# First feed-forward pair: when the token sums are formed, and which buffer holds the gate scratch

A Trainium2 kernel in Tile, reviewed for correctness before it was run.

## The reference

~~~python
import jax, jax.numpy as jnp
from jax import lax
import numpy as np
D_MODEL = 1024
BATCH = 1
SEQ = 1024
DEPTH = 1
GDN_HEADS = 4
GDN_DK = 128
GDN_DV = 128
CONV_K = 4
GLA_HEADS = 4
GLA_DK = 64
GLA_DV = 128
GLA_RANK = 16
GLA_NORMALIZER = 16.0
CHUNK = 64
D_FF = 2816
ALPHA = (2.0 * DEPTH) ** 0.25
INIT_BETA = (8.0 * DEPTH) ** -0.25
LN_EPS = 1e-5
RMS_EPS = 1e-6
GDN_QK_W = GDN_HEADS * GDN_DK
GDN_V_W = GDN_HEADS * GDN_DV
GLA_QK_W = GLA_HEADS * GLA_DK
GLA_V_W = GLA_HEADS * GLA_DV
MIX_W = GDN_V_W + GLA_V_W
CONV_CH = 2 * GDN_QK_W + GDN_V_W
PROJ_SPLITS = (CONV_CH, GDN_V_W, GDN_HEADS, GDN_HEADS, GLA_QK_W, GLA_QK_W, GLA_V_W, GLA_V_W, GLA_RANK)
PROJ_DIM = sum(PROJ_SPLITS)
kernel_name = "hybrid_gdn_gla_macaron_deepnorm"
def _split_points(sizes):
    pts, acc = [], 0
    for s in sizes[:-1]:
        acc += s
        pts.append(acc)
    return pts
def _layer_norm(x, g, b):
    xf = x.astype(jnp.float32)
    mu = jnp.mean(xf, -1, keepdims=True)
    var = jnp.mean(jnp.square(xf - mu), -1, keepdims=True)
    return ((xf - mu) * lax.rsqrt(var + LN_EPS) * g + b).astype(x.dtype)
def _swiglu(x, w_gate, w_up, w_down):
    return (jax.nn.silu(x @ w_gate) * (x @ w_up)) @ w_down
def _causal_conv(x, w):
    return lax.conv_general_dilated(
        x, w[:, None, :].astype(x.dtype), window_strides=(1,), padding=((CONV_K - 1, 0),),
        dimension_numbers=("NWC", "WIO", "NWC"), feature_group_count=x.shape[-1])
def _l2norm(x):
    return x * lax.rsqrt(jnp.sum(jnp.square(x), -1, keepdims=True) + RMS_EPS)
def _gated_rmsnorm(o, gate, w):
    o = o * lax.rsqrt(jnp.mean(jnp.square(o), -1, keepdims=True) + RMS_EPS) * w
    return o * jax.nn.silu(gate)
def _to_chunks(t):
    b, l, h, d = t.shape
    return t.reshape(b, l // CHUNK, CHUNK, h, d).transpose(0, 3, 1, 2, 4)
def _scalars_to_chunks(t):
    b, l, h = t.shape
    return t.reshape(b, l // CHUNK, CHUNK, h).transpose(0, 3, 1, 2)
def _from_scan(o):
    n, b, h, c, d = o.shape
    return o.transpose(1, 0, 3, 2, 4).reshape(b, n * c, h, d)
def _gated_delta_rule(q, k, v, beta, g):
    dv = v.shape[-1]
    q = q * (GDN_DK ** -0.5)
    G = jnp.cumsum(g, axis=-1)
    causal = jnp.tril(jnp.ones((CHUNK, CHUNK), bool))
    strict = jnp.tril(jnp.ones((CHUNK, CHUNK), bool), -1)
    decay = jnp.exp(jnp.where(causal, G[..., :, None] - G[..., None, :], -jnp.inf))
    kk = jnp.einsum("bhncd,bhnsd->bhncs", k, k)
    a_low = jnp.where(strict, beta[..., None] * kk * decay, 0.0)
    eye = jnp.eye(CHUNK, dtype=q.dtype)
    rhs = jnp.concatenate([v * beta[..., None], k * (beta * jnp.exp(G))[..., None]], -1)
    sol = lax.linalg.triangular_solve(a_low + eye, rhs, left_side=True, lower=True,
                                      unit_diagonal=True)
    u, w = sol[..., :dv], sol[..., dv:]
    qk = jnp.einsum("bhncd,bhnsd->bhncs", q, k) * decay
    q_dec = q * jnp.exp(G)[..., None]
    k_dec = k * jnp.exp(G[..., -1:] - G)[..., None]
    g_last = jnp.exp(G[..., -1])
    def step(S, xs):
        u_c, w_c, qk_c, qd_c, kd_c, gl_c = xs
        v_new = u_c - jnp.einsum("bhcd,bhde->bhce", w_c, S)
        o = jnp.einsum("bhcd,bhde->bhce", qd_c, S) + jnp.einsum("bhcs,bhse->bhce", qk_c, v_new)
        S = S * gl_c[..., None, None] + jnp.einsum("bhcd,bhce->bhde", kd_c, v_new)
        return S, o
    xs = tuple(jnp.moveaxis(t, 2, 0) for t in (u, w, qk, q_dec, k_dec, g_last))
    b, h = q.shape[0], q.shape[1]
    S0 = jnp.zeros((b, h, GDN_DK, dv), q.dtype)
    _, o = lax.scan(step, S0, xs)
    return _from_scan(o)
def _gla(q, k, v, logg):
    dv = v.shape[-1]
    q = q * (GLA_DK ** -0.5)
    bcum = jnp.cumsum(logg, axis=-2)
    causal = jnp.tril(jnp.ones((CHUNK, CHUNK), bool))[..., None]
    def step(S, xs):
        q_c, k_c, v_c, b_c = xs
        diff = b_c[:, :, :, None, :] - b_c[:, :, None, :, :]
        dec = jnp.exp(jnp.where(causal, diff, -jnp.inf))
        att = jnp.einsum("bhik,bhjk,bhijk->bhij", q_c, k_c, dec)
        o = jnp.einsum("bhik,bhkv->bhiv", q_c * jnp.exp(b_c), S) + jnp.einsum("bhij,bhjv->bhiv", att, v_c)
        b_last = b_c[:, :, -1]
        S = S * jnp.exp(b_last)[..., None] + jnp.einsum(
            "bhjk,bhjv->bhkv", k_c * jnp.exp(b_last[:, :, None] - b_c), v_c)
        return S, o
    xs = tuple(jnp.moveaxis(t, 2, 0) for t in (q, k, v, bcum))
    b, h = q.shape[0], q.shape[1]
    S0 = jnp.zeros((b, h, GLA_DK, dv), q.dtype)
    _, o = lax.scan(step, S0, xs)
    return _from_scan(o)
def _token_mixer(h, w_in, conv_w, a_log, dt_bias, gdn_norm_w, w_gk, b_gk, gla_norm_w, w_out):
    bsz, l, _ = h.shape
    f32 = jnp.float32
    proj = h @ w_in
    qkv_a, z_a, beta_a, dec_a, q_b, k_b, v_b, g_b, lr_b = jnp.split(proj, _split_points(PROJ_SPLITS), -1)
    qkv = jax.nn.silu(_causal_conv(qkv_a, conv_w)).astype(f32)
    q_a, k_a, v_a = jnp.split(qkv, [GDN_QK_W, 2 * GDN_QK_W], -1)
    q_a = _l2norm(q_a.reshape(bsz, l, GDN_HEADS, GDN_DK))
    k_a = _l2norm(k_a.reshape(bsz, l, GDN_HEADS, GDN_DK))
    v_a = v_a.reshape(bsz, l, GDN_HEADS, GDN_DV)
    beta = jax.nn.sigmoid(beta_a.astype(f32))
    g = -jnp.exp(a_log.astype(f32)) * jax.nn.softplus(dec_a.astype(f32) + dt_bias.astype(f32))
    o_a = _gated_delta_rule(_to_chunks(q_a), _to_chunks(k_a), _to_chunks(v_a),
                            _scalars_to_chunks(beta), _scalars_to_chunks(g))
    o_a = _gated_rmsnorm(o_a, z_a.astype(f32).reshape(bsz, l, GDN_HEADS, GDN_DV),
                         gdn_norm_w.astype(f32)).reshape(bsz, l, GDN_V_W)
    logg = jax.nn.log_sigmoid((lr_b @ w_gk + b_gk).astype(f32)) / GLA_NORMALIZER
    q_b = q_b.astype(f32).reshape(bsz, l, GLA_HEADS, GLA_DK)
    k_b = k_b.astype(f32).reshape(bsz, l, GLA_HEADS, GLA_DK)
    v_b = v_b.astype(f32).reshape(bsz, l, GLA_HEADS, GLA_DV)
    logg = logg.reshape(bsz, l, GLA_HEADS, GLA_DK)
    o_b = _gla(_to_chunks(q_b), _to_chunks(k_b), _to_chunks(v_b), _to_chunks(logg))
    o_b = _gated_rmsnorm(o_b, g_b.astype(f32).reshape(bsz, l, GLA_HEADS, GLA_DV),
                         gla_norm_w.astype(f32)).reshape(bsz, l, GLA_V_W)
    mix = jnp.concatenate([o_a, o_b], -1).astype(h.dtype)
    return mix @ w_out
def setup_inputs(seed: int = 0) -> dict:
    key = jax.random.key(seed)
    ks = jax.random.split(key, 24)
    nrm = lambda k, shape, s: jax.random.normal(k, shape, jnp.float32) * s
    x = jax.random.normal(ks[0], (BATCH, SEQ, D_MODEL), jnp.float32)
    col_scale = jnp.concatenate([
        jnp.ones((2 * GDN_QK_W,)), jnp.full((GDN_V_W,), INIT_BETA), jnp.ones((GDN_V_W + 2 * GDN_HEADS,)),
        jnp.ones((2 * GLA_QK_W,)), jnp.full((GLA_V_W,), INIT_BETA), jnp.ones((GLA_V_W + GLA_RANK,))])
    w_in = nrm(ks[1], (DEPTH, D_MODEL, PROJ_DIM), D_MODEL ** -0.5) * col_scale
    conv_w = nrm(ks[2], (DEPTH, CONV_K, CONV_CH), CONV_K ** -0.5)
    a_log = jnp.log(jax.random.uniform(ks[3], (DEPTH, GDN_HEADS), jnp.float32, 1.0, 16.0))
    dt = jnp.exp(jax.random.uniform(ks[4], (DEPTH, GDN_HEADS), jnp.float32, np.log(1e-3), np.log(1e-1)))
    dt_bias = dt + jnp.log(-jnp.expm1(-dt))
    gdn_norm_w = 1.0 + nrm(ks[5], (DEPTH, GDN_DV), 0.02)
    w_gk = nrm(ks[6], (DEPTH, GLA_RANK, GLA_QK_W), GLA_RANK ** -0.5)
    b_gk = nrm(ks[7], (DEPTH, GLA_QK_W), 0.1)
    gla_norm_w = 1.0 + nrm(ks[8], (DEPTH, GLA_DV), 0.02)
    w_out = nrm(ks[9], (DEPTH, MIX_W, D_MODEL), MIX_W ** -0.5 * INIT_BETA)
    def ffn(k):
        k1, k2, k3 = jax.random.split(k, 3)
        return (nrm(k1, (DEPTH, D_MODEL, D_FF), D_MODEL ** -0.5),
                nrm(k2, (DEPTH, D_MODEL, D_FF), D_MODEL ** -0.5 * INIT_BETA),
                nrm(k3, (DEPTH, D_FF, D_MODEL), D_FF ** -0.5 * INIT_BETA))
    f1g, f1u, f1d = ffn(ks[10])
    f2g, f2u, f2d = ffn(ks[11])
    ln = lambda kg, kb: (1.0 + nrm(kg, (DEPTH, D_MODEL), 0.02), nrm(kb, (DEPTH, D_MODEL), 0.02))
    ln1_g, ln1_b = ln(ks[12], ks[13])
    ln2_g, ln2_b = ln(ks[14], ks[15])
    ln3_g, ln3_b = ln(ks[16], ks[17])
    return {"x": x,
            "ffn1_w_gate": f1g, "ffn1_w_up": f1u, "ffn1_w_down": f1d, "ln1_g": ln1_g, "ln1_b": ln1_b,
            "w_in": w_in, "conv_w": conv_w, "a_log": a_log, "dt_bias": dt_bias, "gdn_norm_w": gdn_norm_w,
            "w_gk": w_gk, "b_gk": b_gk, "gla_norm_w": gla_norm_w, "w_out": w_out,
            "ln2_g": ln2_g, "ln2_b": ln2_b,
            "ffn2_w_gate": f2g, "ffn2_w_up": f2u, "ffn2_w_down": f2d, "ln3_g": ln3_g, "ln3_b": ln3_b}
def reference(x, ffn1_w_gate, ffn1_w_up, ffn1_w_down, ln1_g, ln1_b,
              w_in, conv_w, a_log, dt_bias, gdn_norm_w, w_gk, b_gk, gla_norm_w, w_out,
              ln2_g, ln2_b, ffn2_w_gate, ffn2_w_up, ffn2_w_down, ln3_g, ln3_b):
    for i in range(DEPTH):
        x = _layer_norm(ALPHA * x + 0.5 * _swiglu(x, ffn1_w_gate[i], ffn1_w_up[i], ffn1_w_down[i]),
                        ln1_g[i], ln1_b[i])
        mix = _token_mixer(x, w_in[i], conv_w[i], a_log[i], dt_bias[i], gdn_norm_w[i],
                           w_gk[i], b_gk[i], gla_norm_w[i], w_out[i])
        x = _layer_norm(ALPHA * x + mix, ln2_g[i], ln2_b[i])
        x = _layer_norm(ALPHA * x + 0.5 * _swiglu(x, ffn2_w_gate[i], ffn2_w_up[i], ffn2_w_down[i]),
                        ln3_g[i], ln3_b[i])
    return x
_first_inputs = setup_inputs
def setup_inputs(seed=0):
    import zlib
    import numpy as np
    out = dict(_first_inputs(seed))
    spreads = {}
    factors = {'gdn_norm_w': 29.799,
     'w_gk': 2.699,
     'b_gk': 6.253,
     'gla_norm_w': 31.676,
     'ln2_g': 7.93,
     'ln2_b': 7.904,
     'ln3_g': 8.177,
     'ln3_b': 8.213}
    for name, (base, spread) in spreads.items():
        noise = np.random.default_rng([zlib.crc32(name.encode()), seed]).standard_normal(out[name].shape)
        drawn = base * np.exp(spread * noise) if base else spread * noise
        out[name] = __import__('jax').numpy.asarray(drawn.astype(out[name].dtype))
    for name, factor in factors.items():
        out[name] = (out[name] * factor).astype(out[name].dtype)
    return out
_narrow_inputs = setup_inputs
def setup_inputs(seed=0):
    out = dict(_narrow_inputs(seed))
    wider = {'gdn_norm_w': 3.49, 'gla_norm_w': 3.49, 'ln3_g': 3.22, 'ln3_b': 3.22}
    for name, times in wider.items():
        mean = out[name].mean()
        out[name] = (mean + times * (out[name] - mean)).astype(out[name].dtype)
    return out
_drawn_inputs = setup_inputs
def setup_inputs(seed=0):
    import zlib
    import numpy as np
    out = dict(_drawn_inputs(seed))
    spreads = {}
    factors = {}
    for name, (base, spread) in spreads.items():
        noise = np.random.default_rng([zlib.crc32(name.encode()), seed]).standard_normal(out[name].shape)
        drawn = base * np.exp(spread * noise) if base else spread * noise
        out[name] = __import__('jax').numpy.asarray(drawn.astype(out[name].dtype))
    for name, factor in factors.items():
        out[name] = (out[name] * factor).astype(out[name].dtype)
    return out
~~~

## The kernel before

This version passed the check below.

Parts that the change does not touch are left out, as marked.

~~~python
from contextlib import ExitStack
import numpy as np
import concourse.bass as bass
import concourse.bacc as bacc
import concourse.tile as tile
from concourse import mybir
from concourse.bass_utils import run_bass_kernel_spmd as _run
F32 = mybir.dt.float32
F32R = mybir.dt.float32r
U8 = mybir.dt.uint8
AF = mybir.ActivationFunctionType
ALU = mybir.AluOpType
AX = mybir.AxisListType.X
PSUM = bass.MemoryType.PSUM
P = 128
D = 1024
S = 1024
KB = 8
DFF = 2816
NF = DFF // P
HT = 512
NC = 4
HALVES = [slice(0, HT), slice(HT, D)]
ALPHA = 2.0 ** 0.25
LN_EPS = 1e-5 / ALPHA ** 2
RMS_EPS = 1e-6
BIG = 1.0e4
NH = 4
B0 = 16
LEVELS = (16,)
GLEVELS = (64, 32, 16, 8, 4, 2, 1)
C_ID, C_TRI, C_ONE, C_MP, C_MN, C_BD, C_E8 = 0, 128, 256, 384, 512, 640, 768
C_SEL = 768 + B0
C_END = C_SEL + 2
MASKW = P // 2 * len(GLEVELS)
BANKS = {"pa": 2, "pd": 3, "pm": 3}
BUFS = {"w": 6, "h": 3, "xf": 3, "wr": 7, "f": 4, "g": 6, "gs": 4, "sn": 4, "ev": 9, "raw": 1, "q": 1, "k": 2, "v": 1, "tt": 1, "z": 1, "on": 2, "am": 1, "pt": 1, "qd": 1, "vb": 1,
        "v0": 1, "v1": 1, "kd": 1, "mi": 1, "ui": 1, "wi": 2}
K1, K2 = 12, 8
PRODUCTS = (("P1", 0), ("P2", 1), ("P6", 0), ("P5", 1), ("P7", 0), ("P4", 0), ("P3", 1))
TURNS = "ggdgdgdgdgdgdudududduddudduu"
DEEP = 4
LAST = 4
AHEAD = 1
ORDER = (('L', 0), ('G', 0), ('G', 1), ('G', 2), ('G', 3), ('L', 1))
X0 = 6
EXTRA = ((12, 12, 24, 12, 48, 60), (0, 0, 0, 12, 72, 48))
PG = ((6, 11, 20, 26, 4, 4, 5, 7, 3, 6, 5, 1, 5), (9, 11, 20, 26, 6, 3, 4, 9, 3, 6, 3, 1, 6), (9, 11, 20, 26, 6, 4, 4, 7, 4, 6, 3, 1, 6), (9, 11, 20, 18, 6, 3, 2, 11, 3, 6, 6, 1, 6), (15, 11, 20, 26, 5, 4, 4, 7, 3, 6, 3, 1, 6), (8, 8, 20, 26, 6, 6, 4, 7, 4, 6, 3, 1, 6), (9, 11, 20, 26, 6, 1, 4, 9, 3, 5, 2, 1, 6), (9, 6, 20, 26, 6, 4, 2, 7, 3, 6, 3, 1, 6))
PL = ((10, 13, 5, 8, 5, 4), (13, 15, 5, 21, 5, 4), (10, 15, 5, 9, 4, 4), (23, 15, 5, 8, 5, 4))
PN = (42, 2, 27, 0)
# ... lines 51 to 70 left out
        out.append((p // (2 * b) == i // (2 * b)) & (p % (2 * b) < b))
    return np.concatenate(out, axis=1).astype(np.float32)
class Layer:
    def __init__(self, tc, ctx, a):
        self.tc, self.nc, self.a = tc, tc.nc, a
        pool = lambda name, bufs, **kw: ctx.enter_context(tc.tile_pool(name=name, bufs=bufs, **kw))
        self.cp = pool("cp", 1)
        self.xp = pool("xp", 1)
        self.wp = pool("wp", 1)
        self.sl = pool("sl", 1)
        self.dp = pool("dp", 1, space=bass.MemoryType.DRAM)
        self.ps = pool("ps", 1, space=PSUM)
        self.n = 0
        self.xh = [[None] * KB, [None] * KB]
        self.xl = [[None] * KB, [None] * KB]
        self.acc = [None] * KB
        self.mv = [None] * KB
        self.centred = {}
        self.accd = [self.dp.tile([P, D], F32, name=f"accd{c}", tag=f"accd{c}", bufs=1) for c in range(KB)]
        self.raw, self.sx = {}, {}
        self.x2d = {}
    def nm(self, s):
        self.n += 1
        return f"{s}_{self.n}"
    def bank(self, tag):
        return self.ps.tile([P, HT], F32, name=self.nm(tag), tag=tag, bufs=BANKS[tag])
    def wt(self, pool, shape, tag, bufs, dt=F32):
        return pool.tile([P] + shape, dt, name=self.nm(tag), tag=tag, bufs=bufs)
    def u(self, tag, pool=None):
        return self.wt(pool or self.mp, [HT], tag, BUFS[tag])
    def tiny(self, tag, w=NC):
        return self.wt(self.sp, [w], tag, 2)
    def phase(self, name, side=None):
        return self.tc.tile_pool(name=self.nm(name), bufs=1, reuse_waits="tile")
    def stage(self):
        self.staged = (self.staged + 1) % sum(BUFS[t] for t in ("gs", "sn", "ev"))
        n = self.staged
        for t in ("gs", "sn", "ev"):
            if n < BUFS[t]:
                return self.u(t, self.fx)
            n -= BUFS[t]
    def xtile(self, half, k):
        for x, t in ((self.xh, "xh"), (self.xl, "xl")):
            x[half][k] = self.wt(self.xp, [HT], f"{t}{half}{k}", 1, F32R)
        return self.xh[half][k], self.xl[half][k]
    def split(self, hi, lo, src):
        self.nc.scalar.copy(hi, src)
        self.nc.vector.tensor_tensor(lo, src, hi.bitcast(F32), ALU.subtract)
    def weight(self, src, pool=None, tag="w"):
        out = []
        for sl in HALVES:
            raw = self.u("wr", self.wp)
            self.nc.sync.dma_start(raw[:], src[:, sl])
            hi, lo = [self.wt(pool or self.wp, [HT], tag + t, BUFS[tag], F32R) for t in "hl"]
            self.split(hi[:], lo[:], raw[:])
            out.append((hi, lo))
        return out
    def constants(self, cp):
        nc = self.nc
        self.cst = cp.tile([P, C_END], F32, name="cst")
        self.ident = self.cst[:, C_ID:C_ID + P]
        self.lncol = cp.tile([P, 48], F32, name="lncol")
        self.msk = cp.tile([P, MASKW], U8, name="msk")
        self.small = cp.tile([P, 52], F32, name="small")
        self.rowb = cp.tile([P, 8], F32, name="rowb")
        self.wgk = cp.tile([P, 2 * P], F32, name="wgk")
    def load_constants(self):
        nc, a = self.nc, self.a
        nc.sync.dma_start(self.cst[:], a["cst"])
        nc.sync.dma_start(self.lncol[:], a["lncol"])
        for j in range(0, MASKW, HT):
            w = min(HT, MASKW - j)
            raw = self.u("wr", self.wp)
            nc.sync.dma_start(raw[:, 0:w], a["msk"][:, j:j + w])
            nc.scalar.copy(self.msk[:, j:j + w], raw[:, 0:w])
        nc.sync.dma_start(self.small[:], a["small"])
        nc.sync.dma_start(self.rowb[:], a["row"].partition_broadcast(P))
        nc.sync.dma_start(self.wgk[:], a["wgk"])
        nc.vector.tensor_scalar(self.small[:, 0:50], self.small[:, 0:50], 0.5, None, ALU.mult)
        nc.scalar.activation(self.rowb[:, 4:8], self.rowb[:, 4:8], AF.Exp)
    def load_x(self, half, k):
        h, l = self.xtile(half, k)
        raw = self.raw[half, k] = self.stage()
        self.nc.sync.dma_start(raw[:], self.a["xT"][half, k])
        self.split(h[:], l[:], raw[:])
        if half and k >= KB // 2:
            q = k - KB // 2
            self.token_sums(q, {(i, j): self.raw[i, 4 * j + q] for i in range(2) for j in range(2)})
    def spill(self, c, src):
        self.nc.sync.dma_start(self.accd[c][:], src)
    def load_acc(self, pool):
        for c in range(KB):
            self.acc[c] = self.wt(pool, [D], f"acc{c}", 1)
            self.nc.sync.dma_start(self.acc[c][:], self.accd[c][:])
    def add_out(self, t, c, d):
        self.nc.gpsimd.dma_start(self.accd[c][:, HALVES[d]], t[:], accum_op=ALU.add)
    def proj(self, w, half):
        nc = self.nc
        ps = self.bank("pa")
        xh, xl = self.xh[half], self.xl[half]
        for k in range(KB):
            yield 3
            hi, lo = w[k // 4]
            sl = slice(k % 4 * P, (k % 4 + 1) * P)
            nc.tensor.matmul(ps[:], hi[:, sl], xh[k][:], start=(k == 0), stop=False)
            nc.tensor.matmul(ps[:], hi[:, sl], xl[k][:], start=False, stop=(lo is None and k == KB - 1))
            if lo is not None:
                nc.tensor.matmul(ps[:], lo[:, sl], xh[k][:], start=False, stop=(k == KB - 1))
        return ps
    def down(self, hs, ws, half, scale, cs=range(4), sums=None, cuts=((0, HT), (HT, D)), ahead=1, out=False):
        nc = self.nc
        n = len(hs)
        units = [(c, d, cut) for d, cut in enumerate(cuts) for c in cs]
        while units:
            now, units = units[:ahead], units[ahead:]
            ahead = 1
            yield 3 * n * len(now)
            ps = [self.bank("pd")[:, 0:cut[1] - cut[0]] for c, d, cut in now]
            for part in (range(n - 1), range(n - 1, n)) if len(now) > 1 else (range(n),):
                for p, (c, d, cut) in zip(ps, now):
                    sl, ds = slice(c * P, (c + 1) * P), slice(cut[0] % HT, (cut[1] - 1) % HT + 1)
                    for i in part:
                        (hh, hl), (wh, wl) = hs[i], ws[i][cut[0] // HT]
                        nc.tensor.matmul(p, hh[:, sl], wh[:, ds], start=(i == 0), stop=False)
                        nc.tensor.matmul(p, hh[:, sl], wl[:, ds], start=False, stop=False)
                        nc.tensor.matmul(p, hl[:, sl], wh[:, ds], start=False, stop=(i == n - 1))
            for p, (c, d, cut) in zip(ps, now):
                if out == "first":
                    t = self.u("ev", self.fx)
                    nc.sync.dma_start(t[:], self.a["x"][4 * half + c][:, slice(*cut)])
                    nc.vector.scalar_tensor_tensor(t[:], p, scale / ALPHA, t[:], ALU.mult, ALU.add)
                    nc.sync.dma_start(self.accd[4 * half + c][:, slice(*cut)], t[:])
                    continue
                if out:
                    t = self.u("ev", self.fx)
                    nc.scalar.activation(t[:], p, AF.Copy, scale=scale / ALPHA)
                    self.add_out(t, 4 * half + c, d)
                    continue
                acc = self.acc[4 * half + c][:, slice(*cut)]
                nc.vector.scalar_tensor_tensor(acc, p, scale / ALPHA, acc, ALU.mult, ALU.add,
                                               accum_out=None if sums is None else sums[:, d:d + 1])
    def ln_norm(self, c):
        acc = self.acc[c]
        mv = self.ln_stats(c)
        self.nc.vector.tensor_scalar(acc[:], acc[:], mv[:, 0:1], mv[:, 3:4], ALU.subtract, ALU.mult)
    def ln_stats(self, c, cuts=2):
        nc = self.nc
        acc = self.acc[c]
        st = self.wt(self.sl, [4, 6], "st", 2)
        mv = self.wt(self.sl, [4], "mv", 3)
        w = D // cuts
        for j in range(cuts):
            nc.vector.bn_stats(st[:, j, :], acc[:, j * w:(j + 1) * w])
        nc.vector.bn_aggr(mv[:, 0:2], st[:, 0:cuts])
        nc.vector.tensor_scalar(mv[:, 2:3], mv[:, 1:2], LN_EPS, None, ALU.add)
        nc.gpsimd.tensor_tensor(mv[:, 3:4], mv[:, 2:3], self.mhalf[:, 0:1], ALU.pow)
        return mv
    def ln_row(self, i, d, tags="gb", bufs=1):
        out = []
        for j in range(2):
            t = self.wt(self.hp, [HT], tags[j], bufs)
            self.nc.sync.dma_start(t[:], self.a["lnrow"][2 * i + j, d * HT:(d + 1) * HT].partition_broadcast(P))
            out.append(t)
        return out
    def ln(self, i, half):
        nc = self.nc
        cs = range(4 * half, 4 * half + 4)
        for c in cs:
            self.ln_norm(c)
        self.pull(PN[2 * half])
        for k in range(KB):
            self.pull(PN[2 * half + 1])
            ps = self.bank("pd")
# ... lines 244 to 249 left out
            if i:
                x = self.x2d[half, k] = self.dp.tile([P, HT], F32, name=self.nm("x2d"), tag=f"x2d{half}{k}", bufs=1)
# ... lines 252 to 257 left out
            g, b = self.ln_row(i, d)
            for c in cs:
                acc = self.acc[c][:, d * HT:(d + 1) * HT]
                nc.vector.tensor_tensor(acc, acc, g[:], ALU.mult)
                nc.vector.tensor_tensor(acc, acc, b[:], ALU.add)
    def out_stats(self, c, sums):
        nc = self.nc
        if not c:
            self.rows = [self.ln_row(2, 0), self.ln_row(2, 1, ("hh", "hl"), BUFS["h"])]
        if sums is None:
            mv = self.ln_stats(c, 4)
        else:
            mv, sq = self.wt(self.sl, [4], "mv", 3), self.wt(self.sl, [2], "sq", 2)
            nc.vector.tensor_scalar(mv[:, 0:1], sums[:, 0:1], sums[:, 1:2], 1.0 / D, ALU.add, ALU.mult)
            nc.vector.tensor_scalar(mv[:, 2:3], mv[:, 0:1], -D ** -0.5, None, ALU.mult)
            for d, ds in enumerate(HALVES):
                junk = self.bank("pm")
                nc.scalar.activation(junk[:], self.acc[c][:, ds], AF.Square, bias=mv[:, 2:3], scale=D ** -0.5,
                                     accum_out=sq[:, d:d + 1])
            nc.vector.tensor_scalar(mv[:, 1:2], sq[:, 0:1], sq[:, 1:2], LN_EPS, ALU.add, ALU.add)
            nc.gpsimd.tensor_tensor(mv[:, 3:4], mv[:, 1:2], self.mhalf[:, 0:1], ALU.pow)
            self.centre(c, mv)
        self.mv[c] = mv
    def centre(self, c, mv, ds=(0, 1)):
        for d in ds:
            t = self.centred[c, d] = self.u("xf", self.hp)
            self.nc.vector.scalar_tensor_tensor(t[:], self.acc[c][:, HALVES[d]], mv[:, 0:1], self.rows[d][0][:],
                                                ALU.subtract, ALU.mult)
    def out_rows(self, c):
        nc = self.nc
        mv = self.mv[c]
        for d, ds in enumerate(HALVES):
            acc = self.acc[c][:, ds]
            if (c, d) not in self.centred:
                self.centre(c, mv, (d,))
            nc.vector.scalar_tensor_tensor(acc, self.centred[c, d][:], mv[:, 3:4], self.rows[d][1][:], ALU.mult, ALU.add)
            if c == KB - 1:
                nc.sync.dma_start(self.a["out"][c][:, ds], acc)
        if c < KB - 1:
            nc.sync.dma_start(self.a["out"][c], self.acc[c][:])
    def gate_silu(self, w, half, tanh):
        nc = self.nc
        ps = yield from self.proj(w, half)
        s = self.u(*self.scr)
        if tanh:
            nc.scalar.activation(s[:], ps[:], AF.Tanh, scale=0.5)
            nc.vector.scalar_tensor_tensor(s[:], s[:], 1.0, ps[:], ALU.add, ALU.mult)
        else:
            nc.scalar.activation(s[:], ps[:], AF.Silu)
        return s
    def up(self, w, half, s, pool, tags, bufs):
        ps = yield from self.proj(w, half)
        self.nc.vector.tensor_tensor(s[:], s[:], ps[:], ALU.mult)
        hs = [self.wt(pool, [HT], t, bufs, F32R) for t in tags]
        self.split(hs[0][:], hs[1][:], s[:])
        return hs
    def hidden(self, idx, f, halves, pool, tags, bufs, tanh=False):
        wgu = self.a[f"gu{idx}"]
        wg = self.weight(wgu[f, 0])
        ss, hs = {}, {}
        for half in halves:
            ss[half] = yield from self.gate_silu(wg, half, tanh)
        wu = self.weight(wgu[f, 1])
        for half in halves:
            hs[half] = yield from self.up(wu, half, ss[half], pool, tags, bufs)
        return hs
    def hidden_first(self, pool, tags, bufs):
        wgu = self.a["gu1"]
        wg = [[self.wt(self.wp, [HT], "w" + t, BUFS["w"], F32R) for t in "hl"] for _ in range(2)]
        cuts = (0, P, HT, D)
        for i in range(3):
            sl = slice(cuts[i], cuts[i + 1])
            raw = self.u("wr", self.wp)[:, 0:cuts[i + 1] - cuts[i]]
            self.nc.sync.dma_start(raw, wgu[0, 0][:, sl])
            self.split(*[t[:, cuts[i] % HT:(cuts[i + 1] - 1) % HT + 1] for t in wg[i // 2]], raw)
            self.load_x(0, i)
        for k in range(3, KB):
            self.load_x(0, k)
        wu = self.weight(wgu[0, 1])
        for k in range(KB):
            self.load_x(1, k // 2 + k % 2 * KB // 2)
        hs = {}
        for half in range(2):
            s = now(self.gate_silu(wg, half, False))
            hs[half] = now(self.up(wu, half, s, pool, tags, bufs))
        return hs
    def ffn(self, idx, fs, half, out=False):
        pool, tags, n = (self.fx, ("gh", "gl"), 4) if out else (self.hp, ("hh", "hl"), BUFS["h"])
        for i in range(0, len(fs), 2):
            hs = []
            for f in fs[i:i + 2]:
                h = yield from self.hidden(idx, f, (half,), pool, tags, n, not out)
                hs.append(h[half])
            ws = [self.weight(self.a[f"wd{idx}"][f]) for f in fs[i:i + 2]]
            yield from self.down(hs, ws, half, 0.5 if out else 0.25, ahead=AHEAD, out=out)
    def first_pair(self):
        hs = [self.hidden_first(self.fx, ("gh", "gl"), 4), now(self.hidden(1, 1, (0, 1), self.fx, ("gh", "gl"), 4))]
        ws = [self.weight(self.a["wd1"][f]) for f in range(2)]
        for half in range(2):
            now(self.down([h[half] for h in hs], ws, half, 0.5, out="first"))
    def last_blocks(self, fs):
        with self.phase("ep") as fx:
            self.hp = fx
            self.scr = "xf", fx
            self.load_acc(fx)
            for k in range(KB // 2):
                self.restore(1, k)
            for half in range(2):
                hs = [now(self.hidden(2, f, (half,), fx, ("gh", "gl"), BUFS["g"])) for f in fs]
                self.last_downs(fs, hs, half, fx)
    def last_downs(self, fs, hs, half, fx):
        ws = [self.weight(self.a["wd2"][f], *((fx, "f") if 2 * n < BUFS["f"] else ())) for n, f in enumerate(fs)]
        for c in range(4):
            sums = self.wt(self.sl, [2], "sums", 2) if c < 3 else None
            last = half == 1 and c == 3
            work = self.down([h[half] for h in hs], ws, half, 0.5, [c], sums,
                             ((0, HT), (HT, HT + HT // 2), (HT + HT // 2, D)) if last else ((0, HT), (HT, D)))
            for _ in range(2):
                next(work)
            if half or c:
                self.out_rows(4 * half + c - 1)
            now(work)
            self.out_stats(4 * half + c, sums)
        if half:
            self.out_rows(KB - 1)
    def restore(self, half, k):
        src = self.a["xT"][half, k] if not self.x2d else self.x2d[half, k][:]
        h, l = self.xtile(half, k)
        raw = self.u("wr", self.wp)
        self.nc.sync.dma_start(raw[:], src)
        self.split(h[:], l[:], raw[:])
    def token_sums(self, q, a):
        tt = self.nc.vector.tensor_tensor
        s1, s2 = self.stage(), self.stage()
        tt(s1[:], a[1, 0][:], a[1, 1][:], ALU.add)
        tt(s2[:], s1[:], a[0, 0][:], ALU.subtract)
        tt(a[0, 0][:], a[0, 0][:], a[1, 0][:], ALU.subtract)
        tt(a[0, 1][:], a[0, 1][:], s2[:], ALU.subtract)
        for n, t in (("P6", s2), ("P5", s1), ("P7", a[0, 0]), ("P3", a[0, 1])):
            hl = [self.wt(self.fs, [HT], f"s{n}{q}{e}", 1, F32R) for e in "hl"]
            self.split(hl[0][:], hl[1][:], t[:])
            self.sx[n, q] = hl
    def token_sums_of(self, q):
        a = {}
        for i, j in ((1, 0), (1, 1), (0, 0), (0, 1)):
            a[i, j] = self.stage()
            self.nc.sync.dma_start(a[i, j][:], self.x2d[i, 4 * j + q][:])
        self.token_sums(q, a)
    def tokens(self, n):
        x = lambda half, j: [(self.xh[half][k], self.xl[half][k]) for k in range(4 * j, 4 * j + 4)]
        return {"P1": lambda: x(0, 0), "P2": lambda: x(0, 1), "P4": lambda: x(1, 1)}.get(n, lambda: [self.sx[n, q] for q in range(4)])()
    def weight_sums(self, order, b11, b12, b21, b22):
        tt = self.nc.vector.tensor_tensor
        def load(src):
            t = self.u("wr", self.wp)
            self.nc.sync.dma_start(t[:], src)
            return t
        def parts(t):
            hl = [self.wt(self.wp, [HT], "w" + e, BUFS["w"], F32R) for e in "hl"]
            self.split(hl[0][:], hl[1][:], t[:])
            return hl
        t11, t21 = load(b11), load(b21)
        yield parts(t11)
        t12, t22 = load(b12), load(b22)
        yield parts(t21)
        t2 = self.u("wr", self.wp)
        tt(t11[:], t12[:], t11[:], ALU.subtract)
        tt(t2[:], t22[:], t11[:], ALU.subtract)
        yield parts(t2)
        yield parts(t11)
        for n in order:
# ... lines 429 to 436 left out
    def project(self, ops, hid, up):
# ... lines 438 to 440 left out
        def keep(n, bank):
            kept[n] = self.u("sn", self.fx)
            copy(kept[n][:], bank[:])
        def done(n, w):
            if not up:
                g = self.u("gs", self.fx)
                if w is None:
                    nc.scalar.activation(g[:], banks[0][:], AF.Silu)
# ... lines 449 to 463 left out
        for n, b in PRODUCTS:
            yield
            op = ops[n]
            if not banks:
                banks.extend(self.bank("pa") for _ in range(2))
            ps = banks[b]
            for q, (xh, xl) in enumerate(self.tokens(n)):
                sl = slice(q * P, (q + 1) * P)
                new = n in ("P1", "P2", "P5") and q == 0
                nc.tensor.matmul(ps[:], op[0][:, sl], xh[:], start=new, stop=False, skip_group_check=True)
                nc.tensor.matmul(ps[:], op[0][:, sl], xl[:], start=False, stop=False, skip_group_check=True)
# ... lines 475 to 485 left out
        if up:
            s1, s2 = self.u("sn", self.fx), self.u("sn", self.fx)
            tt(s1[:], hid["21"][:], hid["22"][:], ALU.add)
            tt(s2[:], s1[:], hid["11"][:], ALU.subtract)
# ... lines 490 to 493 left out
    def hidden_part(self, hid, n, t):
# ... lines 495 to 497 left out
        else:
            hl = [self.wt(self.fx, [HT], "g" + e, 4, F32R) for e in "hl"]
        self.split(hl[0][:], hl[1][:], t[:])
        hid[n] = hl
    def down_sums(self, ops, hid, scale):
        nc = self.nc
        banks, ev = [], {}
        def product(n, c):
            if not banks:
                banks.extend(self.bank(t) for t in ("pd", "pm", "pm", "pm", "pd", "pd"))
            hh, hl = hid[n]
# ... lines 509 to 519 left out
            else:
                t = ev[i, j, c] = self.u("ev", self.fx)
                nc.scalar.activation(t[:], ps[:], AF.Copy, scale=scale)
            if n in ("P2", "P3", "P7", "P4"):
# ... lines 524 to 530 left out
    def ffn_pairs(self, idx, fs):
# ... lines 532 to 537 left out
        def plan(f, before, kinds):
            hid = {}
            work, asks = {}, {}
            for kind in "gud":
                if kind == "d":
                    if not before:
                        continue
                    order, blocks = ("P3", "P7", "P4"), quarters(wd[before[0]], wd[before[0] + 1], True)
# ... lines 546 to 586 left out
    def misc(self, half):
# ... lines 588 to 590 left out
        for sl in HALVES:
            raw = self.u("wr", self.wp)
            nc.sync.dma_start(raw[:], self.a["win"][0, :, sl])
            hi = self.wt(self.wp, [HT], "wh", BUFS["w"], F32R)
            nc.scalar.copy(hi[:], raw[:])
            twice = lambda t: t.rearrange("p (k w) -> p k w", w=P)[:, :, P // 2:]
            nc.vector.tensor_tensor(twice(hi), twice(raw), twice(hi).bitcast(F32), ALU.subtract)
            w.append((hi, None))
        bd = sm("bd", 32)
# ... lines 600 to 642 left out
    def conv(self, h, t, half, w):
        nc = self.nc
        ps = yield from self.proj(w, half)
        r = self.wt(self.mp, [HT + 3], "raw", BUFS["raw"])
        cw = lambda j: self.small[:, (4 * t + h) * 4 + j:(4 * t + h) * 4 + j + 1]
        y = self.u("qkv"[t])
# ... lines 649 to 681 left out
    def pull(self, n, skip=0):
        while n > 0 and len(self.urgent) + len(self.filler) > skip:
            q, i = (self.urgent, skip) if skip < len(self.urgent) else (self.filler, skip - len(self.urgent))
            g = q[i]
# ... lines 686 to 898 left out
    def gla(self, p, half, free):
# ... lines 900 to 915 left out
        for c in C2:
            nc.vector.tensor_tensor_scan(ch(b, c), self.cst[:, C_ONE:C_ONE + P], ch(z, c), 0.0, ALU.mult, ALU.add)
        at = [self.u("mi"), self.u("ui")]
        for h in range(2):
            d = self.sc2(diag.rearrange("p (c h) -> p c h", h=2)[:, :, h])
            nc.vector.tensor_tensor(self.v2(at[h][:]), self.bc2(self.ident), d, ALU.mult)
        N = 1.0 / 16.0
        eb = self.u("wi")
        nc.scalar.activation(eb[:], b[:], AF.Exp, scale=N)
        qs = self.u("qd")
        for h in range(2):
            hs = slice(64 * h, 64 * h + 64)
            nc.vector.tensor_tensor(qs[hs, :], qb[h][hs, :], eb[hs, :], ALU.mult)
        bl = self.v2(b[:])[:, :, P - 1:P]
        gl = self.tiny("gla_gl")
        nc.scalar.activation(gl.unsqueeze(2), bl, AF.Exp, scale=N)
        kd = self.u("am")
        nc.vector.tensor_tensor(self.v2(kd[:]), bl.to_broadcast([P, NC, P]), self.v2(b[:]), ALU.subtract)
        nc.scalar.activation(kd[:], kd[:], AF.Exp, scale=N)
        nc.vector.tensor_tensor(kd[:], kd[:], k[:], ALU.mult)
        pull(1)
        pk = self.transposes([ch(kd, c) for c in C2])
        kt = self.u("kd")
        nc.scalar.copy(kt[:], pk[:])
        ke = self.u("am")
        for i, hb in enumerate(GLEVELS):
            pairs = lambda t: t.rearrange("p (n t w) -> p n t w", t=2, w=hb)
            bv = pairs(b)
            ref = bv[:, :, 0, hb - 1:hb].to_broadcast([P, HT // (2 * hb), hb])
            e = self.u("wi")
            ev = pairs(e)
            nc.vector.tensor_tensor(ev[:, :, 0, :], ref, bv[:, :, 0, :], ALU.subtract)
            nc.vector.tensor_tensor(ev[:, :, 1, :], bv[:, :, 1, :], ref, ALU.subtract)
            nc.scalar.activation(e[:], e[:], AF.Exp, scale=N)
            if i:
                nc.vector.tensor_tensor(pairs(ke)[:, :, 0, :], pairs(k)[:, :, 0, :], ev[:, :, 0, :], ALU.mult)
            else:
                nc.vector.tensor_tensor(ke[:], k[:], e[:], ALU.mult)
            qe = self.u("vb")
            qv = qe.rearrange("p (h n w) -> p h n w", h=2, w=hb)
            for h in range(2):
                nc.vector.tensor_tensor(qv[:, h], pairs(qb[h])[:, :, 1, :], ev[:, :, 1, :], ALU.mult)
            pull(3)
            ps = self.bank("pm")
            pv = ps[:].rearrange("p (h c i) -> p h c i", h=2, c=NC)
            qc = qe.rearrange("p (h c i) -> p h c i", h=2, c=NC)
            for c in C2:
                nc.tensor.matmul(pv[:, :, c, :], ch(ke, c), qc[:, :, c, :], start=True, stop=True)
            mask = self.gmask(hb).rearrange("p (n w) -> p n w", w=hb)
            mask = mask.unsqueeze(1).to_broadcast([P, NC, P // (2 * hb), hb])
            for h in range(2):
                nc.vector.copy_predicated(at[h].rearrange("p (c n t w) -> p c n t w", c=NC, t=2, w=hb)[:, :, :, 1, :], mask,
                                          ps[:, HT // 2 * h:HT // 2 * (h + 1)].rearrange("p (c n w) -> p c n w", c=NC, w=hb))
        free()
        on = [self.u("on"), self.u("on")]
        state = self.SB[p]
        for c in C2:
            pull(5)
            po = self.bank("pm")
            for h in range(2):
                pc = ch(po, h)
                nc.tensor.matmul(pc, ch(qs, c), state[:, h * P:(h + 1) * P], start=True, stop=False)
                nc.tensor.matmul(pc, ch(at[h], c), v(h, c), start=False, stop=True)
            pn = self.bank("pm")
            for h in range(2):
                nc.tensor.matmul(ch(pn, h), ch(kt, c), v(h, c), start=True, stop=True)
            for h in range(2):
                hs, cs = slice(64 * h, 64 * h + 64), slice(h * P, (h + 1) * P)
                nc.vector.scalar_tensor_tensor(state[hs, cs], state[hs, cs], gl[hs, c:c + 1], pn[hs, cs],
                                               ALU.mult, ALU.add)
            sso = self.tiny("sso2", 2)
            junk = self.wt(self.sp, [P], "junk", 1)
            for h in range(2):
                nc.scalar.activation(junk[:], ch(po, h), AF.Square, accum_out=sso[:, h:h + 1])
            nc.vector.tensor_scalar(sso[:], sso[:], 1.0 / P, 64.0 * RMS_EPS, ALU.mult, ALU.add)
            nc.gpsimd.tensor_tensor(sso[:], sso[:], self.mhalf[:, 0:2], ALU.pow)
            for h in range(2):
                nc.vector.tensor_scalar(ch(on[h], c), ch(po, h), sso[:, h:h + 1], None, ALU.mult)
        return on, half, 4 + 2 * p, 21 + 6 * p, self.small[:, 49:50]
    def run(self):
        self.mhalf = self.cp.tile([P, 4], F32, name="mhalf")
        self.nc.gpsimd.memset(self.mhalf[:], -0.5)
        self.halo, self.S, self.SB = {}, [None] * NH, [None] * 2
        self.staged = 0
        with self.phase("fs") as self.fs, self.phase("fa") as self.fx:
            self.scr = "gs", self.fx
            self.first_pair()
            self.ffn_pairs(1, range(2, K1))
        with self.phase("ap") as ap:
            self.load_acc(ap)
            with self.phase("hp") as self.hp, self.phase("kp") as kp, self.phase("sp") as self.sp, self.phase("mp") as self.mp:
                self.scr = "xf", self.hp
                self.constants(kp)
                self.load_constants()
                for k in range(KB // 2):
                    self.restore(1, k)
                self.middle()
            for c in range(KB):
                self.spill(c, self.acc[c][:])
        with self.phase("fs") as self.fs, self.phase("fb") as self.fx:
            self.scr = "gs", self.fx
            for q in range(KB // 2):
                now(self.ffn(2, range(q * K2 // 4, (q + 1) * K2 // 4), 1, True))
                self.token_sums_of(q)
            self.ffn_pairs(2, range(K2, NF - LAST))
        self.last_blocks(range(NF - LAST, NF))
    def middle(self):
        self.urgent, self.filler, self.ready = [], [], {}
        prep = lambda u, half: (self.gdn_prep if u[0] == "G" else self.gla_prep)(u[1], half)
        self.filler.append(self.ffn(1, range(K1, NF), 1))
        self.drain(self.ffn(1, range(K1, NF), 0))
        self.pull(X0)
        self.ln(0, 0)
        rows = [(0, 0)]
        for half in range(2):
            tasks = [self.misc(half), prep(ORDER[0], half)]
            if half:
                self.urgent += tasks
                self.ln(1, 0)
                rows.append((1, 0))
                self.filler.append(self.ffn(2, range(K2), 0))
            for t in tasks:
                self.drain(t)
            for n, u in enumerate(ORDER):
                nxt = []
                def free():
                    if n + 1 < len(ORDER):
                        nxt.append(prep(ORDER[n + 1], half))
                        self.urgent.extend(nxt)
                self.pull(EXTRA[half][n])
                done = (self.gdn if u[0] == "G" else self.gla)(u[1], half, free)
                for r in rows:
                    self.ln_rows(*r)
                rows = []
                for t in self.urgent[:]:
                    self.drain(t)
                self.urgent.append(self.finish(*done))
            if not half:
                for t in self.filler[:]:
                    self.drain(t)
                self.ln(0, 1)
                rows = [(0, 1)]
            for t in self.urgent[:]:
                self.drain(t)
        self.ln(1, 1)
        self.ln_rows(1, 1)
        for t in self.filler[:]:
            self.drain(t)
def now(work):
    while True:
        try:
            next(work)
        except StopIteration as e:
            return e.value
def build(tc, aps):
    with ExitStack() as ctx:
        Layer(tc, ctx, aps).run()
def layout(i):
    c = np.ascontiguousarray
    x = np.asarray(i["x"])[0]
    d = {"x": c(x.reshape(KB, P, D))}
    d["xT"] = c(x.reshape(2, HT, KB, P).transpose(0, 2, 3, 1))
    for n in (1, 2):
        gu = np.stack([np.asarray(i[f"ffn{n}_w_gate"])[0], np.asarray(i[f"ffn{n}_w_up"])[0]])
        d[f"gu{n}"] = c(gu.reshape(2, KB, P, NF, P).transpose(3, 0, 2, 1, 4).reshape(NF, 2, P, D))
        d[f"wd{n}"] = c(np.asarray(i[f"ffn{n}_w_down"])[0].reshape(NF, P, D))
    rows = [np.asarray(i[f"ln{n}_{s}"])[0] for n in (1, 2, 3) for s in "gb"]
    d["lnrow"] = c(np.stack(rows))
    d["lncol"] = c(np.stack(rows).reshape(6, KB, P).transpose(2, 0, 1).reshape(P, 48))
    d["cst"] = consts()
    d["msk"] = masks()
# ... lines 1087 to 1112 left out
def kernel(**inputs):
# ... lines 1114 to 1116 left out
    for name, a in arrays.items():
        aps[name] = nc.dram_tensor(name, a.shape, mybir.dt.from_np(a.dtype), kind="ExternalInput").ap()
    out = nc.dram_tensor("out_0_dram", (KB, P, D), F32, kind="ExternalOutput")
# ... lines 1120 to 1125 left out
~~~

## The change

The opening block loads all sixteen token tiles, and the Vector engine forms the token sums for the later seven-product blocks from them. The change takes the sums out of `load_x` and issues them in `hidden_first` once half 0's gate and up projections are traced. The loads and the first matmuls then no longer queue behind that Vector and Scalar work. The gate scratch of this phase moves from tag `gs` to tag `wr`, which leaves the `gs` slots to the staged tiles.

~~~diff
--- before.py
+++ after.py
@@ -152,11 +152,8 @@
         h, l = self.xtile(half, k)
         raw = self.raw[half, k] = self.stage()
         self.nc.sync.dma_start(raw[:], self.a["xT"][half, k])
         self.split(h[:], l[:], raw[:])
-        if half and k >= KB // 2:
-            q = k - KB // 2
-            self.token_sums(q, {(i, j): self.raw[i, 4 * j + q] for i in range(2) for j in range(2)})
     def spill(self, c, src):
         self.nc.sync.dma_start(self.accd[c][:], src)
     def load_acc(self, pool):
         for c in range(KB):
@@ -339,8 +336,11 @@
         hs = {}
         for half in range(2):
             s = now(self.gate_silu(wg, half, False))
             hs[half] = now(self.up(wu, half, s, pool, tags, bufs))
+            if not half:
+                for q in range(KB // 2):
+                    self.token_sums(q, {(i, j): self.raw[i, 4 * j + q] for i in range(2) for j in range(2)})
         return hs
     def ffn(self, idx, fs, half, out=False):
         pool, tags, n = (self.fx, ("gh", "gl"), 4) if out else (self.hp, ("hh", "hl"), BUFS["h"])
         for i in range(0, len(fs), 2):
@@ -997,9 +997,9 @@
         self.nc.gpsimd.memset(self.mhalf[:], -0.5)
         self.halo, self.S, self.SB = {}, [None] * NH, [None] * 2
         self.staged = 0
         with self.phase("fs") as self.fs, self.phase("fa") as self.fx:
-            self.scr = "gs", self.fx
+            self.scr = "wr", self.wp
             self.first_pair()
             self.ffn_pairs(1, range(2, K1))
         with self.phase("ap") as ap:
             self.load_acc(ap)
~~~

## The check

The check is the build for the chip, then a run in the instruction-level simulator with its race detector on. The run must end, and the outputs must be finite and agree with the reference within bounds. The ways it can end:

A. it passes
B. a data race: two accesses to the same memory (SBUF, PSUM or DRAM) that nothing orders, a PSUM bank conflict among them
C. a semaphore race: a wait that different increments can meet, or an increment or clear that is not ordered with a wait and can change what the wait sees
D. deadlock or hang: instructions wait on each other for ever, whether the build finds the cycle, the simulator stops, or the run times out
E. NaN or inf turns up in an output or on the way
F. wrong values: finite, but they differ from the reference by more than the check allows
G. a read of memory that was never written or still holds another tile's data, or an access out of bounds
H. the build refuses the kernel: no space, an operand or instruction that the hardware rules do not allow, or a check of the builder such as low-precision accumulation
I. the chip stops the program with an error

## The review, before the run

The riskiest place is the slot budget of `stage()`, because the raw token tiles now live much longer. `stage()` steps a counter modulo 4+4+9 = 17: values 0–3 give tag `gs`, 4–7 `sn`, 8–16 `ev`. It picks a tag only. A tile needs a free slot of that tag at its first write, and a slot frees when all accessors of its tile are done.

**Before.** Raw(0,0..7) take values 1–8, and sums are interleaved with the half-1 loads.
- The `gs` tiles are raw(0,0), raw(0,1), raw(0,2), raw(1,2), raw(1,6), s1(q=2), s2(q=2).
- When s2(q=2) is written, raw(0,0) and raw(0,1) are finished. raw(1,6) is finished too, because `a[1, 1]` is last read by `tt(s1[:], a[1, 0][:], a[1, 1][:], ALU.add)`.
- Live tiles are raw(0,2), raw(1,2), s1 and s2, which is exactly four.
- In `sn`, s2(q=3) likewise gets the slot that raw(1,7) leaves after s1. The old order fits, with nothing to spare.

**After.** All sixteen loads come first, then the eight sum tiles.
- Values 1–3 (`gs`): raw(0,0), raw(0,1), raw(0,2).
- Values 4–7 (`sn`): raw(0,3) to raw(0,6). `sn` is full.
- Values 8–16 (`ev`): raw(0,7) and all eight half-1 tiles. `ev` is full.
- s1(0) is call 17, value 0, `gs`: it takes the fourth slot. s2(0) is value 1, `gs`. s1(1) and s2(1) are values 2 and 3, `gs`. s1 and s2 of q=2 and q=3 are values 4–7, `sn`.

s2(0) is a fifth `gs` tile. Its first write is `tt(s2[:], s1[:], a[0, 0][:], ALU.subtract)`. The four holders are:
- s1(0): an input of this very instruction.
- raw(0,0): also an input, and later rewritten in place.
- raw(0,1): released only after q=1, whose s1 and s2 are later `gs` tiles.
- raw(0,2): released only after q=2, whose s1 and s2 need `sn` slots.

The `sn` slots do not help. raw(0,4) frees only after `tt(a[0, 1][:], a[0, 1][:], s2[:], ...)` of q=0, which needs s2(0). raw(0,5) needs q=1, raw(0,6) needs q=2 and raw(0,3) needs q=3.

Reordering does not rescue it either. q=0 or q=1 first needs two `gs` slots with one free, and q=2 or q=3 first needs two `sn` slots with none free. s1(0) does finish with raw(1,4), but that slot is in `ev` and s2(0) cannot use it. The wait is a closed cycle, and the scheduler should find it while building.

**Gate scratch.** Moving `self.scr` to `"wr", self.wp` keeps the silu tile out of `gs`, so s1(0) finds its slot. It does not supply the missing fifth one. `wr` has seven slots. The second pair block holds two scratch tiles while two up-weight raws are loaded, which fits.

**Checked and found safe.**
- Data of the sums: every raw tile is traced before the sums, and the in-place updates keep their order, so the values would be unchanged.
- `hl` tiles in `self.fs`: one slot per name, tag and phase, as before.
- PSUM: `pa` and `pd` use and the start/stop flags are untouched.
- `token_sums_of` in the second phase keeps its own interleaved order, and `self.scr` is set back to `gs` there.
- DRAM accumulators `accd`: the order of stores and accumulating DMAs is untouched.
- Semaphores are generated by the framework, with no hand-written waits in the changed lines.
- Numerics: no arithmetic changed.

The place that deserves the least trust is `s1, s2 = self.stage(), self.stage()` when first called with sixteen raw tiles live in seventeen slots.

A 4%, B 1%, C 0%, D 91%, E 0%, F 1%, G 1%, H 2%, I 0%.

Forecast: D.

## The result

The version deadlocked.

~~~text
DeadlockException: Deadlock detected!
Tile gs_70_270 (needed by I-272, InstTensorTensor from kernel.py::393) is waiting for a slot of tag 'gs' of pool 'fa_2' (bufs=4); all of that tag's slots are held by gs_10_98, gs_14_108, gs_18_118, gs_69_269.
Tile sn_89_313 (needed by I-315, InstTensorTensor from kernel.py::392) is waiting for a slot of tag 'sn' of pool 'fa_2' (bufs=4); all of that tag's slots are held by sn_21_124, sn_24_130, sn_27_136, sn_30_142.
Tile wh_211_864 (needed by I-866, InstTensorCopy from kernel.py::117) is waiting for a slot of tag 'wh' of pool 'wp' (bufs=6); all of that tag's slots are held by wh_189_771, wh_191_775, wh_193_780, wh_198_801, wh_201_820, wh_206_842.
Tile pa_223_928 (needed by I-930, InstMatmult from kernel.py::473) is waiting for a slot of tag 'pa' of pool 'ps' (bufs=2); all of that tag's slots are held by pa_195_784, pa_196_785.
Tile wr_238_1007 (needed by I-1008, InstDMACopy from kernel.py::413) is waiting for a slot of tag 'wr' of pool 'wp' (bufs=7); all of that tag's slots are held by wr_204_838, wr_205_840, wr_209_860, wr_210_862, wr_214_883, wr_233_985, wr_234_987.
If the tiles on a line above must be live at the same time, raise bufs= for their tag or give some of them another tag.
  line 1121, in kernel: with tile.TileContext(nc) as tc:
~~~

## The repair

A later version passed the same check. Against the failing version:

~~~diff
--- before.py
+++ after.py
@@ -334,18 +334,19 @@
         for k in range(KB):
             self.load_x(1, k // 2 + k % 2 * KB // 2)
         hs = {}
         for half in range(2):
             s = now(self.gate_silu(wg, half, False))
             hs[half] = now(self.up(wu, half, s, pool, tags, bufs))
             if not half:
                 for q in range(KB // 2):
                     self.token_sums(q, {(i, j): self.raw[i, 4 * j + q] for i in range(2) for j in range(2)})
+        self.raw = {}
         return hs
     def ffn(self, idx, fs, half, out=False):
         pool, tags, n = (self.fx, ("gh", "gl"), 4) if out else (self.hp, ("hh", "hl"), BUFS["h"])
         for i in range(0, len(fs), 2):
             hs = []
             for f in fs[i:i + 2]:
                 h = yield from self.hidden(idx, f, (half,), pool, tags, n, not out)
                 hs.append(h[half])
             ws = [self.weight(self.a[f"wd{idx}"][f]) for f in fs[i:i + 2]]
@@ -382,19 +383,19 @@
             self.out_rows(KB - 1)
     def restore(self, half, k):
         src = self.a["xT"][half, k] if not self.x2d else self.x2d[half, k][:]
         h, l = self.xtile(half, k)
         raw = self.u("wr", self.wp)
         self.nc.sync.dma_start(raw[:], src)
         self.split(h[:], l[:], raw[:])
     def token_sums(self, q, a):
         tt = self.nc.vector.tensor_tensor
-        s1, s2 = self.stage(), self.stage()
+        s1, s2 = [self.u("wr", self.wp) for _ in range(2)] if self.raw else [self.stage(), self.stage()]
         tt(s1[:], a[1, 0][:], a[1, 1][:], ALU.add)
         tt(s2[:], s1[:], a[0, 0][:], ALU.subtract)
         tt(a[0, 0][:], a[0, 0][:], a[1, 0][:], ALU.subtract)
         tt(a[0, 1][:], a[0, 1][:], s2[:], ALU.subtract)
         for n, t in (("P6", s2), ("P5", s1), ("P7", a[0, 0]), ("P3", a[0, 1])):
             hl = [self.wt(self.fs, [HT], f"s{n}{q}{e}", 1, F32R) for e in "hl"]
             self.split(hl[0][:], hl[1][:], t[:])
             self.sx[n, q] = hl
     def token_sums_of(self, q):
~~~

## Which parts matter

Each of these was run through the same check:

- only the part of the repair at lines 343 to 343 (from `return hs`) of the failing version: deadlocked, as before
- only the part of the repair at lines 391 to 391 (from `s1, s2 = self.stage(), self.stage()`) of the failing version: passed the check

## Why

**The fault.** The change moves `self.token_sums(q, ...)` out of `load_x` to a point after all sixteen token loads, but the sums still take their tiles from `s1, s2 = self.stage(), self.stage()`. `stage()` steps a counter modulo 4 + 4 + 9 = 17 and picks only the tag: values 0–3 give `gs`, 4–7 `sn`, 8–16 `ev`.

**The count.** The counter starts at 0, so the first load takes value 1.
- `raw(0,0)` to `raw(0,2)` take 1–3, tag `gs`.
- `raw(0,3)` to `raw(0,6)` take 4–7, tag `sn`, which is then full.
- `raw(0,7)` and the eight half-1 tiles take 8–16, tag `ev`, which is then full.
- For q=0, `s1` is value 0 and `s2` is value 1. Both are `gs`, with one slot left.

Numbering every `nm()` call from the phases `fs_1` and `fa_2` gives `gs_10`, `gs_14`, `gs_18` for the first three raw tiles, `sn_21`, `sn_24`, `sn_27`, `sn_30` for the next four, and `gs_69`, `gs_70` for `s1` and `s2` of q=0. These are the tool's names.

**The first wait.** The waiter is `gs_70`, first written by `tt(s2[:], s1[:], a[0, 0][:], ALU.subtract)` (line 393). All four holders are written earlier in the code, and all their last readers come no earlier than this instruction.
- `gs_10` and `gs_69` are its own inputs, and both are read again by later splits of q=0.
- `gs_14` is released in the q=1 call. That call needs two `gs` tiles, first written after `gs_70`.
- `gs_18` is released in the q=2 call, which needs two `sn` tiles.

**The second wait.** `sn_89` is `s1` of q=2 (line 392). Its holders are `raw(0,3)` to `raw(0,6)`, written earlier and released in the q=3, q=0, q=1 and q=2 calls. None of the four calls can finish, so the cycle is closed. If q=0 and q=1 could run, they would free `sn_24` and `sn_27`, which is enough for q=2. The `gs` shortage is therefore the root.

**The other three lines.** They are later in code order: a weight split (line 117), the first matmul of `project` (473) and a load in `weight_sums` (413). `project` reads `self.sx` through `tokens`, so they read as work piled up behind the missing sums. Parts of that code are left out, so this link is an inference.

**Why the old order fitted.** Each `token_sums` call ran right after its last half-1 load. When the counter came round to `gs`, the q=0 and q=1 calls had released `raw(0,0)` and `raw(0,1)`, and `s2` of q=2 takes the slot that `raw(1,6)` leaves once `s1` is formed. In `sn`, `s2` of q=3 takes the slot of `raw(1,7)` in the same way.

**The repair.** The run with only line 391 changed passed, so that line is the cure. `s1` and `s2` now come from `wr`, seven slots in `wp`. Every `wr` tile written earlier is a weight load or the half-0 gate scratch, and none of those waits for a sum. The sixteen raw tiles keep their 3 + 4 + 9 slots, and each q can finish and release its own. The cycle is gone, not merely hidden.

`self.raw = {}` alone deadlocked as before, since the sums still called `stage()`. In the printed code, beside line 391 it only decides what `token_sums_of` uses later. Without it `self.raw` stays non-empty and those sums take `wr` too, which also passed.

**Not settled.** Raising `bufs`, as the tool suggests, is not run. For `gs` or `sn` it would also change the modulus in `stage()` and move some tiles to another tag. Whether the move of `self.scr` to `wr` was needed is not run either.

## On a chip

No harm could reach a chip, because the exception is raised while the schedule is built, at `with tile.TileContext(nc) as tc:`, so no program exists to run. This rests on the tool message.

## The review in hindsight

The forecast of D was right, and the step that decided it was the count of `stage()` values after the loads: "s2(0) is a fifth `gs` tile". The review named the instruction, the four holders and the reason each stays live, and the tool printed the same four as `gs_10`, `gs_14`, `gs_18` and `gs_69`. It also closed the way out by reordering, with "q=2 or q=3 first needs two `sn` slots with none free", which is the tool's second line.

One side remark is too strong: "Moving `self.scr` to `"wr", self.wp` keeps the silu tile out of `gs`, so s1(0) finds its slot." The half-0 scratch is last read by the split inside `up`, which is traced before the sums. Left in `gs`, it would have released its slot for `s1` of q=0 anyway. The verdict does not depend on it.

## What to carry to other kernels

When a consumer is moved later than the loads it reads, count again how many of those tiles are live at its first write, tag by tag. A ring that spreads tiles over several tags does not pool their slots: a tile needs a free slot of its own tag, however many the others have. If a consumer's temporaries share a tag with inputs that only it or later consumers release, and the slots do not cover both, look for a tag whose holders do not wait for that consumer, and count that tag's slots too. Here that one line made the build pass.
